# A change to a kernel

A Trainium2 kernel in Tile for eight cores. Each change is traced through the code before it is run; then its result is given, and at the end why.

## The inputs

From the reference program:

~~~python
D_MODEL = 1024
BATCH = 1
SEQ = 512
DEPTH = 2
N_HEADS = 16
HEAD_DIM = D_MODEL // N_HEADS
N_KV_HEADS = 4
GROUP = N_HEADS // N_KV_HEADS
ROT_DIM = HEAD_DIM // 4
ROPE_THETA = 500000.0
WINDOW = 128
BLOCK = 128
CONV_WIDTH = D_MODEL
CONV_K = 3
D_FF = -(-8 * D_MODEL // (3 * 256)) * 256
Q_W = N_HEADS * HEAD_DIM
KV_W = N_KV_HEADS * HEAD_DIM
IN_COLS = Q_W + 2 * KV_W + 3 * CONV_WIDTH + 2 * D_MODEL
RMS_EPS = 1e-6
NEG_INF = -1e30
kernel_name = "hybrid_gated_swa_shortconv_encoder"
_drawn_inputs = setup_float32
def setup_float32(seed: int = 0) -> dict:
    key = jax.random.key(0)
    ks = jax.random.split(key, 16)
    f32 = jnp.float32
    def nrm(k, shape, fan_in):
        return jax.random.normal(k, shape, f32) * (fan_in ** -0.5)
    def gain(k):
        return 1.0 + 0.05 * jax.random.normal(k, (DEPTH, D_MODEL), f32)
    return {
        "x": jax.random.normal(ks[0], (BATCH, SEQ, D_MODEL), f32),
        "g_pre_mix": gain(ks[1]),
        "w_in": nrm(ks[2], (DEPTH, D_MODEL, IN_COLS), D_MODEL),
        "attn_sink": 0.5 * jax.random.normal(ks[3], (DEPTH, N_HEADS), f32),
        "conv_w": nrm(ks[4], (DEPTH, CONV_K, CONV_WIDTH), CONV_K),
        "w_attn_proj": nrm(ks[5], (DEPTH, Q_W, D_MODEL), Q_W),
        "w_conv_proj": nrm(ks[6], (DEPTH, CONV_WIDTH, D_MODEL), CONV_WIDTH),
        "w_out": nrm(ks[7], (DEPTH, D_MODEL, D_MODEL), D_MODEL),
        "g_post_mix": gain(ks[8]),
        "g_pre_ffn": gain(ks[9]),
        "w_gate": nrm(ks[10], (DEPTH, D_MODEL, D_FF), D_MODEL),
        "w_up": nrm(ks[11], (DEPTH, D_MODEL, D_FF), D_MODEL),
        "w_down": nrm(ks[12], (DEPTH, D_FF, D_MODEL), D_FF),
        "g_post_ffn": gain(ks[13]),
    }
def setup_float32(seed=0):
    import zlib
    import numpy as np
    out = dict(_drawn_inputs(seed))
    spreads = {}
    factors = {'attn_sink': 8.0}
    for name, (base, spread) in spreads.items():
        noise = np.random.default_rng([zlib.crc32(name.encode()), seed]).standard_normal(out[name].shape)
        drawn = base * np.exp(spread * noise) if base else spread * noise
        out[name] = __import__('jax').numpy.asarray(drawn.astype(out[name].dtype))
    for name, factor in factors.items():
        out[name] = (out[name] * factor).astype(out[name].dtype)
    return out
def setup_inputs():
    return {k: jnp.asarray(v).astype(jnp.bfloat16) for k, v in setup_float32(0).items()}
~~~

## The kernel

This version passes the check below. Parts that the changes do not touch are left out, as marked.

~~~python
import re
import numpy as np
import ml_dtypes
from concourse import bass, mybir
_CORES = ("core_a", "core_b", "hbm")
AF = mybir.ActivationFunctionType
OP = mybir.AluOpType
BF = mybir.dt.bfloat16
F32 = mybir.dt.float32
I32 = mybir.dt.int32
G8 = [list(range(8))]
D = 1024
SEQ = 512
CH = 2
CW = SEQ // CH
NB = CW // 128
EPS = 1e-6
FK = 22
NF = 352
def input_shard_spec():
    c = _CORES
    return {
        "x": (None, None, c),
        "g_pre_mix": (None, c),
        "g_post_mix": (None, c),
        "g_pre_ffn": (None, c),
        "g_post_ffn": (None, c),
        "attn_sink": (None, c),
        "conv_w": (None, None, c),
        "w_attn_proj": (None, None, c),
        "w_conv_proj": (None, None, c),
        "w_out": (None, None, c),
        "w_gate": (None, None, c),
        "w_up": (None, None, c),
        "w_down": (None, None, c),
    }
def _consts():
    ident = np.eye(128, dtype=np.float32)
    i = np.arange(128)
    mask_prev = np.where(i[None, :] >= i[:, None], 0.0, -1e30)
    mask_next = np.where(i[None, :] <= i[:, None], 0.0, -1e30)
    swap = np.zeros((128, 128), np.float32)
    for h in range(2):
        for j in range(8):
            a, b = h * 64 + j, h * 64 + j + 8
            swap[a, b] = swap[b, a] = 1.0
    id2 = np.concatenate([np.eye(64), np.eye(64)], axis=1)
    sw2 = np.concatenate([swap[:64, :64], swap[:64, :64]], axis=1)
    dup = np.concatenate([np.concatenate([id2, sw2], axis=1), np.zeros((64, 256))], axis=0)
    return np.concatenate([ident, mask_prev, mask_next, swap, dup], axis=1).astype(ml_dtypes.bfloat16)
def _rope():
    pos = np.arange(SEQ, dtype=np.float32)
    ang = np.stack([pos * np.float32(500000.0 ** (-(2.0 * j) / 16.0)) for j in range(8)])
    cos = np.concatenate([np.cos(ang), np.cos(ang)])
    sin = np.concatenate([np.sin(ang), -np.sin(ang)])
    return np.concatenate([cos, sin], axis=1).astype(ml_dtypes.bfloat16)
NUDGE = {}
class Plan:
    LAT = {"PE": 0.2, "DVE": 0.13, "ACT": 0.15, "POOL": 0.13, "SP": 0.0}
    ENGINES = ("PE", "DVE", "ACT", "POOL", "SP")
    TICK = 3.4133
    PHASE = 1.73
    SHARED = "kv kv_0 q q_0 qkv rc rs kp kr vt vn xr xn1 xn3 xn4 xy xbc xR".split()
    bias = 8.0
    def __init__(self, slots):
        self.ops = []
        self.at = {}
        self.slots = slots
        self.filler = None
    def add(self, name, eng, dur, deps, emit, alloc=None, uses=(), dma=None, follows=()):
        assert name not in self.at, name
        self.at[name] = len(self.ops)
        m = re.match(r"(?:send[a-z]+)?([01i])([01])(.*)", name)
        lead = bool(m) and (m.group(2) == "0" or m.group(3) in self.SHARED)
        choice = dur if isinstance(dur, dict) else {eng: dur}
        self.ops.append(
            dict(
                name=name,
                choice=choice,
                two=isinstance(dur, dict),
                deps=list(deps),
                emit=emit,
                alloc=[] if alloc is None else (alloc if isinstance(alloc, list) else [alloc]),
                uses=list(uses),
                dma=dma,
                follows=list(follows),
                lead=lead,
            )
        )
    def prepare(self):
        ops = self.ops
        n = len(ops)
        self.pred = pred = [[self.at[d] for d in o["deps"]] for o in ops]
        self.maker = maker = {k: i for i, o in enumerate(ops) for _, k in o["alloc"]}
        self.users = {k: 0 for k in maker}
        for i, o in enumerate(ops):
            for k in o["uses"]:
                self.users[k] += 1
                if maker[k] not in pred[i]:
                    pred[i].append(maker[k])
        self.head = [[self.at[d] for d in o["follows"]] for o in ops]
        self.tail = [[] for _ in ops]
        self.succ = [[] for _ in ops]
        for i in range(n):
            for j in pred[i]:
                self.succ[j].append(i)
            for j in self.head[i]:
                self.tail[j].append(i)
        self.prio = prio = [0.0] * n
        left = [len(s) for s in self.succ]
        todo = [i for i in range(n) if not left[i]]
        while todo:
            i = todo.pop()
# ... lines 114 to 119 left out
            for j in pred[i]:
                left[j] -= 1
                if not left[j]:
                    todo.append(j)
    def order(self, nudge=()):
        ops, pred, succ, head, tail, maker = self.ops, self.pred, self.succ, self.head, self.tail, self.maker
        n = len(ops)
        prio = [p + self.bias * o["lead"] for p, o in zip(self.prio, ops)]
        for i, d in nudge:
            prio[i] += d
        missing = [len(p) + len(q) for p, q in zip(pred, head)]
        ready = {i: 0.0 for i in range(n) if not missing[i]}
        free = dict.fromkeys(self.ENGINES, 0.0)
        held = {c: [[0.0, None] for _ in range(k)] for c, k in self.slots.items()}
# ... lines 134 to 140 left out
        TICK, PHASE = self.TICK, self.PHASE
        def rate(k):
            if k not in streak:
                if cols.get(k - 1, 0.0) >= 3060:
                    streak[k] = rate_streak(k - 1) + 1
                else:
                    streak[k] = 0
            return (0.000833, 0.000417)[1] if streak[k] == 1 else (0.000833 if streak[k] == 0 else 0.000513)
        def rate_streak(k):
            rate(k)
            return streak[k]
        def matmul(t, c):
            while c > 0:
                k = int((t + PHASE) / TICK)
                r = rate(k)
                room = (k + 1) * TICK - PHASE - t
                m = min(c, room / r + 1e-6)
                cols[k] = cols.get(k, 0.0) + m
                t += m * r
                c -= m
            return t
        out = []
        for _ in range(n):
# ... lines 164 to 185 left out
            if e == "PE":
                gap = t - free["PE"]
                if self.filler and gap > 0.5:
# ... lines 189 to 192 left out
                    )
                    if f is not None:
                        g = free["PE"] + 0.05
                        while True:
# ... lines 197 to 206 left out
            x = fin + self.LAT[e]
            if o["dma"] is not None:
                s = max(fifo, t + {"POOL": 0.37, "SP": 1.2}[e])
                fifo = s + o["dma"]
# ... lines 211 to 222 left out
            for j in succ[i] + tail[i]:
                missing[j] -= 1
                if not missing[j]:
                    ready[j] = max([end[p] for p in pred[j]] + [begun[p] for p in head[j]])
            out.append((t, i, e))
# ... lines 228 to 234 left out
def kernel(tc, ins, outs):
    nc = tc.nc
    V, A, PE, SP = nc.vector, nc.scalar, nc.tensor, nc.sync
    ET = mybir.EngineType
# ... lines 239 to 242 left out
    T = {}
# ... lines 244 to 249 left out
    ):
        pid = SP.partition_id()
        def zt(key):
            t = T[key] = pz.tile([128, 2 * CW], F32, name="z")
            return t
        def st(key):
            t = T[key] = ps.tile([128, 512], F32, name="S")
            return t
        def mt(key):
            t = T[key] = pm.tile([128, CW], F32, name="sm")
            return t
        def wk(key, shape, dt, name, bufs=1):
            t = T[key] = work.tile(shape, dt, name=name, bufs=bufs)
            return t
        xin = keep.tile([128, 4, 128], BF, name="xin")
        cdram = nc.inline_tensor(_consts(), name="consts")
        cst = keep.tile([128, 768], BF, name="cst")
        rope = nc.inline_tensor(_rope(), name="rope")
        tab = keep.tile([128, 2, SEQ], BF, name="tab")
        ident = cst[:, 0:128]
        maskp = cst[:, 128:256]
        maskn = cst[:, 256:384]
        swap = cst[:, 384:512]
        id2 = cst[0:64, 512:640]
        sw2 = cst[0:64, 640:768]
        cos = tab[:, 0, :]
        sin = tab[:, 1, :]
        gv0 = keep.tile([2, 128], BF, name="gv0")
        gv = keep.tile([8, 128], BF, name="gv")
        gp1 = keep.tile([1, 4, 128], BF, name="gp1")
        sk1 = keep.tile([1, 4], BF, name="sk1")
        gt0 = keep.tile([128, 2], F32, name="gt0")
        gt = keep.tile([128, 8], F32, name="gt")
        gpost = keep.tile([128, 4, 128], F32, name="gpost")
        onesb = keep.tile([1, 128], BF, name="onesb")
        identf = keep.tile([128, 128], F32R, name="identf")
        sink = keep.tile([128, 4], F32, name="sink")
        nsink = keep.tile([128, 4], F32, name="nsink")
        xR = [keep.tile([128, NB, 128], F32R, name=f"xR{c}") for c in range(CH)]
        fill = keep.tile([128, 256], BF, name="fill")
        taps = keep.tile([128, 2, 3, 128], BF, name="taps")
        win = ins["w_in"]
        kvo = (pid // 2) * 64
        col = {
            "q": pid * 128,
            "k": kvo + 1024,
            "v": kvo + 1280,
            "cb": pid * 128 + 1536,
            "cc": pid * 128 + 2560,
            "cx": pid * 128 + 3584,
            "ga": pid * 128 + 4608,
            "gb": pid * 128 + 5632,
        }
        W = [dict(), dict()]
        for l in range(2):
            for n in ("q", "kv", "cc", "cx", "cb", "ga", "gb", "w_conv_proj", "w_attn_proj", "w_out"):
                W[l][n] = keep.tile([128, 8, 128], BF, name=f"w{l}{n}")
            for n in ("w_gate", "w_up"):
                W[l][n] = keep.tile([128, 8, NF], BF, name=f"w{l}{n}")
            W[l]["w_down"] = keep.tile([128, FK, 128], BF, name=f"w{l}down")
        def pieces(l, n, parts):
            def cut(dur, dst, src):
                step = 8 // parts
                return [
                    (dur / parts, dst[:, i * step : (i + 1) * step, :], src[:, i * step : (i + 1) * step, :])
                    for i in range(parts)
                ]
            if n in col:
                width = 64 if n in ("k", "v") else 128
                t = W[l]["kv"] if width == 64 else W[l][n]
                o = 64 if n == "v" else 0
                return cut(
# ... lines 322 to 341 left out
        def load(l, n, after, parts=1, depth=2):
            for i, (dur, dst, s) in enumerate(pieces(l, n, parts)):
                name = f"load{l}{n}{i}"
                def emit(dst=dst, s=s, prev=load.queue[-depth : 1 - depth]):
                    d = SP.dma_start(out=dst, in_=s)
                    for a in prev + after:
                        tc.add_manual_dep(
                            d.ins,
                            last[a].ins.name,
                            mybir.DependencyInfo(mybir.DependencyClass.Sync, mybir.DependencyReason.DATA),
                            reason="pace",
                        )
                    return d
# ... lines 355 to 357 left out
        load.queue = []
        last = {}
        def loaded(l, n):
            names = [o["name"] for o in plan.ops if o["name"].startswith(f"load{l}{n}") and o["name"][len(f"load{l}{n}"):].isdigit()]
            assert names, n
            return names
        bufs = {}
        for l in range(2):
            for c in range(CH):
                for n in ("x", "y", "o", "v", "m", "f"):
# ... lines 368 to 370 left out
                    else:
                        bufs[n, l, c] = bufs[n, 0, c] if l else keep.tile([128, k, CW], BF, name=f"r{n}{c}")
                for n in ("xs", "ms", "ys", "fs"):
                    bufs[n, l, c] = keep.tile([128, NB, 8, 2], F32, name=f"r{n}{l}{c}")
                    T[n, l, c] = keep.tile([128, NB, 2], F32, name=f"s{n}{l}{c}")
# ... lines 376 to 379 left out
        with tc.collective(replica_groups=G8, shared_outs=[b[:] for b in uniq], sems=n_sems) as cc:
            sems = list(cc.sems)
            def send_now(dst, src, pattern):
                s = sems.pop(0)
                inc = cc.remote_dma_broadcast_einops(
                    dst, src, remote_sem=s, repeat=pattern, sizes={"a": 16} if "a b" in pattern else None
                )
                return cc.wait_inc(s, inc, acquire=[dst])
            ROWS = "R (a b) c -> S (R a) b c"
            def send(name, deps, dst, src, pattern=ROWS, dur=1.456):
                add(name, "POOL", 0.37, deps, lambda: send_now(dst(), src(), pattern), dma=dur)
            def dve(name, dur, deps, f, **k):
                add(name, "DVE", dur, deps, f, **k)
            def act(name, dur, deps, f, **k):
                add(name, "ACT", dur, deps, f, **k)
            def pe(name, dur, deps, f, **k):
                add(name, "PE", dur, deps, f, **k)
            def rsqrt(k, recv):
                l, c, n = recv
                def red():
                    ms = wk(k + "ms", [128, NB], F32, "ms" + k[1:])
                    return V.tensor_reduce(
                        ms[:],
                        bufs[n, l, c][:].rearrange("p b r e -> p b (r e)"),
                        axis=mybir.AxisListType.X,
                        op=OP.add,
                    )
                dve(k + "r", 0.1, [f"send{n}{l}{c}"], red)
                def seed():
                    w = wk(k + "w", [128, NB], F32, "nw" + k[1:])
                    return V.tensor_scalar(
                        w[:].bitcast(I32),
                        T[k + "ms"][:].bitcast(I32),
                        -0.5,
                        float(0x5F3759DF),
                        op0=OP.mult,
                        op1=OP.add,
                    )
                def hh():
                    h = wk(k + "h", [128, NB], F32, "nh" + k[1:])
                    for b in range(NB):
                        w = T[k + "w"][:, b : b + 1]
                        r = V.scalar_tensor_tensor(
                            h[:, b : b + 1], w, T[k + "ms"][:, b : b + 1], w, op0=OP.mult, op1=OP.mult
                        )
                    return r
                def qq():
                    q = wk(k + "q", [128, NB], F32, "nq" + k[1:])
                    return V.scalar_tensor_tensor(
                        q[:], T[k + "h"][:], -10.0 / 3.0, T[k + "h"][:], op0=OP.add, op1=OP.mult
                    )
                def fin():
                    y = wk(k + "y", [128, NB], F32R, "ny" + k[1:])
                    return V.scalar_tensor_tensor(
                        y[:], T[k + "q"][:], 5.0, T[k + "w"][:], op0=OP.add, op1=OP.mult
                    )
# ... lines 436 to 441 left out
                def bc():
                    p = mt(k + "pb")
                    for b in range(NB):
                        i = PE.matmul(
                            p[:, b * 128 : (b + 1) * 128],
                            T[k + "y"][:, b : b + 1].broadcast_to([128, 128]),
                            identf[:],
                            start=True,
                            stop=True,
                        )
                    return i
# ... lines 453 to 468 left out
            def sums(k, src, scale, depss, n, l, c, uses=()):
                S = T[n, l, c]
# ... lines 471 to 500 left out
                def tr():
                    p = st(k + "xt")
                    for b in range(NB):
                        i = PE.matmul(p[:, b * 128 : (b + 1) * 128], src(b), idn, start=True, stop=True)
                    return i
# ... lines 506 to 565 left out
            def rows(t):
                return t[:, 0:CW].rearrange("p (b c) -> p b c", b=NB)
# ... lines 568 to 571 left out
                def pg():
                    t = wk(k + "pg", [128, NB, 128], F32, "pg" + k[1:])
                    return V.tensor_tensor(
                        t[:], rows(T[p]), gpost[:, gi, :].unsqueeze(1).broadcast_to([128, NB, 128]), op=OP.mult
                    )
                dve(k + "pg", 0.335, [f"gpost{gi // 2}", p, k + "s0", k + "s1"], pg, uses=[p])
                for b in range(NB):
                    def up(b=b):
                        if nxt is None and b == 0:
                            wk(k + "xo", [128, NB, 128], BF, "xo" + k[1:])
                        dst = xR[c] if nxt is not None else T[k + "xo"]
                        return V.scalar_tensor_tensor(
                            dst[:, b, :],
                            T[k + "pg"][:, b, :],
                            T[k + "y"][:, b : b + 1].bitcast(F32),
                            xR[c][:, b, :].bitcast(F32),
                            op0=OP.mult,
                            op1=OP.add,
                        )
# ... lines 591 to 601 left out
                        def store(b=b):
                            row = c * CW + b * 128
                            return SP.dma_start(
                                out=out[0, row : row + 128, :], in_=T["out", c][:, b, :, :].rearrange("p r c -> p (r c)")
                            )
# ... lines 607 to 612 left out
            def gain(n, l):
                return (gt0 if n == "pre_mix" else gt)[:, l : l + 1]
            def sp(name, dur, f, deps=()):
                add(name, "SP", 0.38, deps, f, dma=dur, follows=load.queue[-1:])
                load.queue.append(name)
            def ones():
                V.memset(fill[:], 0.0)
                return V.memset(onesb[:], 1.0)
            dve("fill0", 0.2, [], ones)
            def act0():
                A.activation(wk("act0", [1, 128], BF, "act0")[:], onesb[:], AF.Tanh)
                return A.dma_start(out=gv0[:], in_=ins["g_pre_mix"][:, :])
# ... lines 625 to 627 left out
            dve("init", 0.14, ["id"], lambda: V.tensor_copy(identf[:], ident))
            def sums0():
                for l in range(2):
                    for c in range(CH):
                        for n in ("xs", "ms", "ys", "fs"):
                            r = V.memset(T[n, l, c][:, :, 1:2], EPS / 8 * 64.0 / 9.0)
                return r
            dve("sums0", 0.2, [], sums0)
            def g_pe0():
                p = mt("pg0")
                return PE.matmul(p[:, 0:2], gv0[:], ident[0:2, 0:2], start=True, stop=True)
            pe("g_pe0", 2, ["act0", "id"], g_pe0, alloc=("pm", "pg0"))
            dve("gt0", 0.1, [], lambda: V.tensor_copy(gt0[:], T["pg0"][:, 0:2]), uses=["pg0"])
            def g_pe():
                p = mt("pg")
                return PE.matmul(p[:, 0:8], gv[:], ident[0:8, 0:8], start=True, stop=True)
            pe("g_pe", 8, ["gvl0", "gvl1", "id"], g_pe, alloc=("pm", "pg"))
            dve("gt", 0.1, [], lambda: V.tensor_copy(gt[:], T["pg"][:, 0:8]), uses=["pg"])
            def mk_taps():
                for l in range(2):
                    for i in range(3):
                        r = V.tensor_scalar(taps[:, l, i, :], ident, gt[:, 2 + 3 * l + i : 3 + 3 * l + i], None, op0=OP.mult)
                return r
            dve("taps", 1.0, ["gt"], mk_taps)
            for h in range(2):
                def gp_pe(h=h):
                    p = st(f"pg{h + 1}")
                    return PE.matmul(
                        p[:, 0:256],
                        onesb[:],
                        gp1[:, 2 * h : 2 * h + 2, :].rearrange("o l c -> o (l c)"),
                        start=True,
                        stop=True,
                    )
# ... lines 662 to 674 left out
                )
            def sk_pe():
                p = mt("psk")
                return PE.matmul(p[:, 0:4], onesb[:], sk1[:], start=True, stop=True)
            pe("sk_pe", 4, ["skl", "fill0"], sk_pe, alloc=("pm", "psk"))
            def sk():
                V.tensor_copy(sink[:], T["psk"][:, 0:4])
                return V.tensor_scalar(nsink[:], T["psk"][:, 0:4], -1.0, None, op0=OP.mult)
            dve("sink", 0.2, [], sk, uses=["psk"])
            def tab0():
                V.memset(tab[:, 0, :], 1.0)
                return V.memset(tab[:, 1, :], 0.0)
# ... lines 687 to 698 left out
            def held(f):
                def g():
                    d = f()
                    for a in ("i0xg", "i1xg"):
                        tc.add_manual_dep(
                            d.ins,
                            last[a].ins.name,
                            mybir.DependencyInfo(mybir.DependencyClass.Sync, mybir.DependencyReason.DATA),
                            reason="pace",
                        )
                    return d
                return g
# ... lines 711 to 751 left out
            def window(g):
                return max(0, g - 1), min(3, g + 1) + 1
            def layer(l):
                kr, vn, uu = f"{l}kr", f"{l}vn", f"{l}u"
                def shared():
                    wk(kr, [128, SEQ], BF, "kr")
                    wk(vn, [128, 4, 64], BF, "Vn")
                    u = wk(uu, [128, SEQ + 2], BF, "u")
                    V.memset(u[:, 0:1], 0.0)
                    return V.memset(u[:, SEQ + 1 : SEQ + 2], 0.0)
                dve(f"sh{l}", 0.14, ["01osb", "00cw", "01cw"] if l else [], shared)
                for c in range(CH):
                    first_half(l, c, kr, vn, uu)
                for c in range(CH):
                    second_half(l, c)
            def first_half(l, c, kr, vn, uu):
# ... lines 768 to 792 left out
                def R():
                    return T[k + "xR"]
                def qkv():
                    return V.tensor_tensor(
                        wk(k + "qkv", [128, 2, CW], BF, "qkv" + k[1:])[:],
                        T[k + "b0"][:].rearrange("p (h c) -> p h c", h=2),
                        R()[:].unsqueeze(1).broadcast_to([128, 2, CW]),
                        op=OP.mult,
                    )
# ... lines 802 to 814 left out
                def rot(n, half, m, a, b, dst):
                    def f():
                        p = st(k + n + "p")
                        PE.matmul(p[:, 0:CW], a, T[k + "rc"][0:m, half, :], start=True, stop=False)
                        return PE.matmul(p[:, 0:CW], b, T[k + "rs"][0:m, half, :], start=False, stop=True)
                    pe(k + n + "p", 512, [k + "rc", k + "rs"] + (["cst"] if l == 0 else []), f, alloc=("ps", k + n + "p"))
                    def g(e):
                        if e == "ACT":
                            return A.activation(dst(), T[k + n + "p"][:, 0:CW], AF.Copy)
                        return V.tensor_copy(dst(), T[k + n + "p"][:, 0:CW])
                    add(k + n + "r", None, {"ACT": 0.264, "DVE": 0.331}, [f"sh{l}"], g, uses=[k + n + "p"])
                rot("k", 0, 64, id2, sw2, lambda: T[kr][:, cs])
                rot("q", 1, 128, ident, swap, lambda: wk(k + "qr", [128, CW], BF, "qr" + k[1:])[:])
                def vt():
                    p = st(k + "vt")
                    for b in range(NB):
                        r = PE.matmul(
                            p[:, b * 64 : (b + 1) * 64],
                            T[k + "qkv"][64:128, 0, b * 128 : (b + 1) * 128],
                            ident[64:128, 64:128],
                            start=True,
                            stop=True,
                        )
                    return r
                pe(k + "vt", 128, [k + "qkv"], vt, alloc=("ps", k + "vt"))
                def vnb(e):
                    dst = T[vn][:, c * NB : (c + 1) * NB, :].rearrange("p b d -> p (b d)")
                    if e == "ACT":
                        return A.activation(dst, T[k + "vt"][:, 0:128], AF.Copy)
                    return V.tensor_copy(dst, T[k + "vt"][:, 0:128])
                add(k + "vn", None, {"ACT": 0.2, "DVE": 0.2}, [f"sh{l}"], vnb, uses=[k + "vt"])
                def ev(n, src, dep, other, dst):
                    dve(
                        k + n,
                        0.335,
                        [k + src] + dep,
                        lambda: V.tensor_tensor(dst(), T[k + src], other(), op=OP.mult),
                        uses=[banks[src]],
                    )
# ... lines 854 to 874 left out
                o = c * CW
                def cw():
                    p = st(k + "cw")
                    for i in range(3):
                        r = PE.matmul(
                            p[:, 0:CW], taps[:, l, i, :], T[uu][:, o + i : o + i + CW], start=(i == 0), stop=(i == 2)
                        )
                    return r
                pe(k + "cw", 768, ["taps", f"{l}0uu", f"{l}1uu"], cw, alloc=("ps", k + "cw"))
                dve(
# ... lines 885 to 887 left out
                    lambda: V.tensor_tensor(T[k + "cbr"][:], T[k + "cw"][:, 0:CW], T[k + "cbr"][:], op=OP.mult),
                    uses=[k + "cw"],
                )
                send(f"sendv{l}{c}", [k + "cv"], lambda: bufs["v", l, c][:], lambda: T[k + "cbr"][:])
                def gg():
                    t = wk(k + "gg", [128, 2, CW], BF, "gg" + k[1:])
                    return V.tensor_tensor(
                        t[:],
                        T[k + "b3"][:].rearrange("p (g c) -> p g c", g=2),
                        R()[:].unsqueeze(1).broadcast_to([128, 2, CW]),
                        op=OP.mult,
                    )
                dve(k + "gg", 0.6, [k + "ga", k + "gb", k + "xR"], gg, uses=[k + "b3"])
                act(
                    k + "tg",
                    0.52,
                    [k + "gg"],
                    lambda: A.activation(T[k + "gg"][:], T[k + "gg"][:], AF.Tanh, scale=0.5),
                )
                for b in range(NB):
# ... lines 908 to 913 left out
                    def cols(b=b):
                        if b == 0:
                            pass
                        wk(f"{k}a{b}mx", [128, 2], F32, f"mx{b}" + k[1:])
                        wk(f"{k}a{b}nm", [128, 2], F32, f"nm{b}" + k[1:])
                        wk(f"{k}a{b}den", [128, 2], F32, f"den{b}" + k[1:])
                        wk(f"{k}a{b}es", [128, 2], F32, f"es{b}" + k[1:])
                        wk(f"{k}a{b}rec", [128, 2], F32, f"rec{b}" + k[1:])
                    def sc(bs=bs, k0=k0, k1=k1, nk=nk, g=g, kb_=kb_):
                        p = [st(f"{kb_}{h}S") for h in range(2)]
                        for h in range(2):
                            hs = slice(h * 64, (h + 1) * 64)
                            r = PE.matmul(
                                p[h][:, 0 : nk * 128],
                                T[k + "qr"][hs, bs],
                                T[kr][hs, k0 * 128 : k1 * 128],
                                start=True,
                                stop=False,
# ... lines 932 to 945 left out
                    pe(
                        kb_ + "S",
                        128 * (nk + 2 * (nk - 1)) + 200,
                        [k + "qr"] + [x + "kr" for x in need],
                        sc,
                        alloc=[("ps", f"{kb_}{h}S") for h in range(2)],
                    )
                    for h in range(2):
                        i = f"{kb_}{h}"
                        def mx(i=i, h=h, nk=nk, cols=cols, kb_=kb_):
                            if h == 0:
                                cols()
                            return V.tensor_reduce(
                                T[kb_ + "mx"][:, h : h + 1],
                                T[i + "S"][:, 0 : nk * 128],
                                axis=mybir.AxisListType.X,
                                op=OP.max,
                            )
                        dve(i + "mx", 0.07 + 0.131 * nk, [f"{kb_}0mx"] if h else [], mx, uses=[i + "S"])
                        def ex(i=i, h=h, nk=nk, kb_=kb_):
                            P = wk(i + "P", [128, 384], BF, "P" + i[1:])
                            return A.activation(
                                P[:, 0 : nk * 128],
                                T[i + "S"][:, 0 : nk * 128],
                                AF.Exp,
                                scale=0.125,
                                bias=T[kb_ + "nm"][:, h : h + 1],
                                accum_out=T[kb_ + "den"][:, h : h + 1],
                            )
                        act(i + "P", 0.2 + 0.12 * nk, [kb_ + "nm"], ex, uses=[i + "S"])
                    dve(
                        kb_ + "nm",
                        0.08,
                        [f"{kb_}0mx", f"{kb_}1mx", "sink"],
                        lambda kb_=kb_: V.scalar_tensor_tensor(
                            T[kb_ + "nm"][:],
# ... lines 982 to 988 left out
                    dve(
# ... lines 990 to 992 left out
                        lambda kb_=kb_: V.tensor_tensor(
                            T[kb_ + "es"][:], T[kb_ + "nm"][:], sink[:, 2 * l : 2 * l + 2], op=OP.add
                        ),
                    )
# ... lines 997 to 1016 left out
                    for h in range(2):
                        i = f"{kb_}{h}"
                        def diag(e, i=i, h=h, kb_=kb_):
                            t = wk(i + "dg", [128, 128], BF, "dg" + i[1:])
                            r = T[kb_ + "rec"][:, h : h + 1]
                            if e == "ACT":
                                return A.activation(t[:], ident, AF.Copy, scale=r)
                            return V.tensor_scalar(t[:], ident, r, None, op0=OP.mult)
                        add(i + "dg", None, {"DVE": 0.163, "ACT": 0.2}, [kb_ + "rec"], diag)
                        def ptr(i=i, nk=nk):
                            p = st(i + "pt")
                            for j in range(nk):
                                js = slice(j * 128, (j + 1) * 128)
                                r = PE.matmul(p[:, js], T[i + "P"][:, js], T[i + "dg"][:], start=True, stop=True)
                            return r
                        pe(i + "pt", 128 * nk, [i + "dg", i + "P"], ptr, alloc=("ps", i + "pt"))
                        def ptc(e, i=i, nk=nk):
                            P = wk(i + "PT", [128, 384], BF, "PT" + i[1:])
                            if e == "ACT":
                                return A.activation(P[:, 0 : nk * 128], T[i + "pt"][:, 0 : nk * 128], AF.Copy)
                            return V.tensor_copy(P[:, 0 : nk * 128], T[i + "pt"][:, 0 : nk * 128])
                        add(i + "PT", None, {"ACT": 0.06 + 0.105 * nk, "DVE": 0.07 + 0.131 * nk}, [], ptc, uses=[i + "pt"])
                        def pv(i=i, h=h, bs=bs, k0=k0, nk=nk, first=(b == 0 and h == 0)):
                            if first:
                                st(k + "oT")
                            for j in range(nk):
                                r = PE.matmul(
                                    T[k + "oT"][h * 64 : (h + 1) * 64, bs],
                                    T[vn][:, k0 + j, :],
                                    T[i + "PT"][:, j * 128 : (j + 1) * 128],
                                    start=(j == 0),
                                    stop=(j == nk - 1),
                                )
                            return r
                        d = [i + "PT"] + [x + "vn" for x in need]
                        if b == 0 and h == 0:
                            pe(i + "pv", 128 * nk, d, pv, alloc=("ps", k + "oT"))
                        else:
                            pe(i + "pv", 128 * nk, d + [f"{k}a00pv"], pv, uses=[k + "oT"])
                act(
                    k + "osb",
                    0.264,
                    [f"{k}a{b}{h}pv" for b in range(NB) for h in range(2)],
                    lambda: A.activation(wk(k + "osb", [128, CW], BF, "osb" + k[1:])[:], T[k + "oT"][:, 0:CW], AF.Copy),
                    uses=[k + "oT"],
                )
                send(f"sendo{l}{c}", [k + "osb"], lambda: bufs["o", l, c][:], lambda: T[k + "osb"][:])
            def second_half(l, c):
                k = f"{l}{c}"
                for n, w, m, g in (("zc", "w_conv_proj", "m2", 1), ("za", "w_attn_proj", "m1", 0)):
                    src = bufs["v" if n == "zc" else "o", l, c]
                    mm(
                        k + n,
# ... lines 1070 to 1072 left out
                        lambda kk, src=src: src[:, kk, :],
                        [f"send{'v' if n == 'zc' else 'o'}{l}{c}"] + loaded(l, w),
                    )
                    dve(
                        k + m,
                        0.335,
                        [k + n, k + "tg"],
                        lambda n=n, m=m, g=g: V.scalar_tensor_tensor(
                            wk(k + m, [128, CW], BF, m + k[1:])[:],
                            T[k + "gg"][:, g, :],
                            1.0,
                            T[k + n],
# ... lines 1085 to 1089 left out
                dve(
                    k + "mi",
                    0.2,
                    [k + "m1", k + "m2"],
                    lambda: V.tensor_tensor(
                        T[k + "m1"][:], T[k + "m1"][:], T[k + "m2"][:], op=OP.add
                    ),
                )
                send(f"sendm{l}{c}", [k + "mi"], lambda: bufs["m", l, c][:], lambda: T[k + "m1"][:])
                rowmm(k + "mp", [8], W[l]["w_out"], bufs["m", l, c], [[f"sendm{l}{c}"] + loaded(l, "w_out")])
                xdep = [f"xR{c}"] if l == 0 else []
                post(k + "m", l, c, l, "ms", ("y", l, gain("pre_ffn", l)), xdep)
                pre_scale(k + "y", (l, c, "ys"), False)
                yb = bufs["y", l, c]
                for j in range(3):
# ... lines 1105 to 1107 left out
                    for half, (n, w) in enumerate((("g", "w_gate"), ("u", "w_up"))):
# ... lines 1109 to 1117 left out
                        dve(
                            kj + n + "r",
                            0.335,
                            [kj + "g", kj + "u", k + "yR"],
                            lambda n=n, kj=kj, m=m: V.tensor_tensor(
                                wk(kj + n + "r", [128, CW], BF, f"f{n}r" + kj[1:])[0:m, :],
                                T[kj + n][0:m, :],
                                T[k + "yR"][0:m, :],
                                op=OP.mult,
                            ),
# ... lines 1128 to 1140 left out
                        [kj + "gr", kj + "ur"],
                        lambda kj=kj, m=m: V.tensor_tensor(
                            T[kj + "ur"][0:m, :],
                            T[kj + "gr"][0:m, :],
                            T[kj + "ur"][0:m, :],
                            op=OP.mult,
                        ),
                    )
                    dve(
                        kj + "f",
                        0.335,
                        [kj + "a", kj + "t"],
                        lambda kj=kj, m=m: V.scalar_tensor_tensor(
                            T[kj + "ur"][0:m, :],
                            T[kj + "t"][0:m, :],
                            1.0,
                            T[kj + "ur"][0:m, :],
                            op0=OP.add,
                            op1=OP.mult,
                        ),
                    )
                    send(
                        f"sendf{l}{c}{j}",
                        [kj + "f"],
                        lambda j=j, nb=nb: bufs["f", l, c][:, 8 * j : 8 * j + nb, :],
                        lambda kj=kj, m=m: T[kj + "ur"][0:m, :],
                        dur=1.456 if j < 2 else 1.092,
                    )
                rowmm(
                    k + "fp",
                    [8, 8, 6],
                    W[l]["w_down"],
                    bufs["f", l, c],
                    [[f"sendf{l}{c}{j}"] + loaded(l, "w_down") for j in range(3)],
                )
                post(k + "f", l, c, 2 + l, "fs", ("x", 1, gain("pre_mix", 1)) if l == 0 else None, [])
            for n in ("k", "v", "q", "cc", "cx", "cb", "ga", "gb"):
                load(1, n, [], 2 if n in ("k", "v") else 4, 3)
            for n in ("w_conv_proj", "w_attn_proj", "w_out"):
                load(1, n, [], 2, 3)
            for n, depth in (("w_gate", 3), ("w_up", 3), ("w_down", 8)):
                load(1, n, [], 4, depth)
            layer(0)
            layer(1)
            def filler():
                p = pz.tile([128, 2 * CW], F32, name="z")
                return PE.matmul(p[:, 0:CW], fill[:, 0:128], fill[:], start=True, stop=True)
            plan.filler = dict(name="fill", emit=filler, two=False)
            with tc.manual_schedule(engines={ET.PE, ET.Activation, ET.DVE, ET.Pool, ET.SP}):
                plan.prepare()
                for o, e in plan.order([(plan.at[k], d) for k, d in NUDGE.items()]):
                    last[o["name"]] = o["emit"](e) if o["two"] else o["emit"]()
~~~

## The check

Each version is built for the chip and then run in the instruction-level simulator with its race detector on. The run must end, and the outputs must be finite and agree with the reference within bounds. A version can fail by a data race, a semaphore race, a deadlock, NaN or inf, wrong values, a read of memory that it has not written, or a refusal by the build. The simulator fills memory that was never written with NaN and refuses most reads of bytes that still belong to an earlier tile. Tile gives a tile its slot at its first write; tiles of one tag take their slots in the order in which the code first writes them, while other ready work may be reordered; a deadlock over slots is found when the kernel is built. The race detector takes semaphore waits and drains, with what follows from them, as order. Queue order serves between TensorE's matmuls and transposes, except in the row-tile case below; on another engine it does not order a compute instruction's write after an earlier compute instruction's read, whatever the distance. It also counts as data races, when nothing orders them, two engines on one PSUM bank and 32-partition quadrant, reads included; two matmuls from different row tiles of one tiling mode into one bank and quadrant; and two Pool instructions in which different Q7 cores both read or both write the same 16 partitions, the cores being counted from each operand's start partition. A wait on an engine's compute instruction covers its earlier compute instructions. Most reads of SBUF or PSUM bytes last written under another tensor's name are refused, padding included.

## Change 1, to the kernel above

~~~diff
--- before.py
+++ after.py
@@ -54,14 +54,129 @@
     cos = np.concatenate([np.cos(ang), np.cos(ang)])
     sin = np.concatenate([np.sin(ang), -np.sin(ang)])
     return np.concatenate([cos, sin], axis=1).astype(ml_dtypes.bfloat16)
-NUDGE = {}
+NUDGE = {
+    "fill0": -10, "act0": 3.25, "xin": -7.5, "id": 16.25, "init": 3, "sums0": 0.75, "g_pe0": 58, "gt0": -5.5,
+    "g_pe": 5.25, "gt": 2.5, "taps": -2.75, "gp_pe0": 34.75, "gpost0": -1, "gp_pe1": 6.25, "gpost1": 65.5,
+    "sk_pe": -20, "sink": 11, "tab0": 8.25, "load0k0": -20, "load0v0": 9.25, "tab1": -8.25, "tab2": 6.25,
+    "load0q0": -0.25, "cst": 32, "skl": -22.5, "gvl0": 25.75, "gvl1": -1.5, "i0tr": 21.75, "i0xg": -5,
+    "sendx00": -11.25, "i0s0": -31.5, "i0s1": -31, "sendxs00": 3.5, "xR0": -10.5, "i1tr": -18.5, "i1xg":
+    -11.25, "sendx01": -10.5, "i1s0": 3, "i1s1": 13.75, "sendxs01": -20, "xR1": -47.5, "load0cc0": 9,
+    "load0cx0": 11.75, "load0cb0": 7.75, "load0gb0": -4.25, "gpl0": 16.25, "gpl1": 5.25, "load0w_conv_proj0":
+    -9.5, "load0w_attn_proj0": -20.25, "load0w_out0": 0.5, "load0w_out1": 2.25, "load0w_gate0": 1.5,
+    "load0w_gate1": -3.5, "load0w_gate3": -1.25, "load0w_up0": -15.75, "load0w_up1": -8, "load0w_up2": 0.75,
+    "load0w_up3": -10.25, "load0w_down0": -29.75, "load0w_down1": 2.25, "load0w_down2": -10.75,
+    "load0w_down3": 2.25, "load0w_down4": -13.5, "load0w_down5": -3.5, "load0w_down6": -4, "load0w_down7":
+    0.25, "load0w_down8": 1.5, "load0w_down9": -21.25, "load0w_down10": -18.25, "load0w_down11": -23.75,
+    "load0w_down12": -26.5, "load0w_down13": 22.75, "load0w_down14": -3.5, "load0w_down15": 6.5, "load1k0":
+    -7.75, "load1k1": -18, "load1v0": 3.5, "load1v1": -4.25, "load1q0": -5.5, "load1q1": 7, "load1q3": -13.75,
+    "load1cc0": 5.25, "load1cc1": 9, "load1cc2": -5.5, "load1cc3": 28.5, "load1cx0": -58.25, "load1cx1": -1.5,
+    "load1cx2": 3, "load1cx3": 2, "load1cb0": -3.25, "load1cb1": 1.25, "load1cb2": 4, "load1cb3": 6.75,
+    "load1ga0": 4.5, "load1ga1": -1.75, "load1ga2": 7.25, "load1ga3": -38, "load1gb0": 6.25, "load1gb1": -8.5,
+    "load1gb2": -5.25, "load1gb3": 6.25, "load1w_conv_proj0": -21.5, "load1w_conv_proj1": 5.25,
+    "load1w_attn_proj0": 7, "load1w_attn_proj1": 8.75, "load1w_out0": 14.25, "load1w_out1": 50.5,
+    "load1w_gate0": 17.75, "load1w_gate1": -0.25, "load1w_gate2": 14.5, "load1w_gate3": 9.75, "load1w_up0": 5,
+    "load1w_up1": 36.75, "load1w_up2": -1.25, "load1w_up3": 9, "load1w_down0": 9, "load1w_down1": 9,
+    "load1w_down2": 9, "load1w_down3": -16.75, "load1w_down4": 15, "load1w_down5": 2, "load1w_down6": 16,
+    "load1w_down7": 21.25, "load1w_down8": -11.5, "load1w_down9": 10.5, "load1w_down10": 9, "load1w_down11":
+    9.25, "load1w_down12": 9, "load1w_down13": 9, "load1w_down14": 4.25, "load1w_down15": 6.5, "sh0": -3.25,
+    "00xr": 3, "00xn1": -4.5, "00xn3": -6, "00xn4": -13.75, "00xy": -23.75, "00xbc": -0.25, "00xR": -10,
+    "00xR2": -11.25, "00kv_0": 0.5, "00kv": 5, "00q_0": 3.75, "00q": 5.25, "00cc_0": -12, "00cc": -2,
+    "00cx_0": -12.75, "00cx": 6.5, "00cb": -15, "00ga_0": 11.25, "00ga": -13, "00gb_0": -59.25, "00gb": 26.25,
+    "00qkv": -7, "00rc": -23.5, "00rs": -22.75, "00kp": 11.5, "00qp": -32.5, "00qr": -6.25, "00vt": 6, "00vn":
+    1, "00ccr": -6, "00uu": 43.75, "00cbr": -22.75, "00cw": -14, "sendv00": 5.5, "00gg": -9.25, "00tg": 15.5,
+    "00a0S": 23, "00a00mx": -0.25, "00a00P": -25.5, "00a01P": 13.75, "00a0nm": -8.25, "00a0es": 11.5,
+    "00a0den": 4, "00a0rec": 9, "00a00dg": -9.5, "00a00pt": 7.75, "00a00PT": -0.75, "00a00pv": -2.25,
+    "00a01dg": -24.25, "00a01pt": 17, "00a01PT": -17.75, "00a01pv": -2, "00a1S": 6.25, "00a10mx": 17.25,
+    "00a10P": 4.25, "00a11P": 15, "00a1sm": 9.75, "00a1es": -7.5, "00a1den": 4.5, "00a1rec": -5.75, "00a10dg":
+    14.75, "00a10pt": 11.5, "00a10PT": -7.25, "00a10pv": -14.5, "00a11dg": -9.5, "00a11pt": 24.75, "00a11PT":
+    -51.5, "00a11pv": 29, "00osb": 3.25, "sendo00": -2.75, "01xn1": 13.25, "01xn4": 9.75, "01xy": -3.25,
+    "01xbc": 4, "01xR": -4.25, "01xR2": 15.5, "01kv_0": 2.25, "01kv": 32.5, "01q_0": -72, "01q": -6.25,
+    "01cc_0": -95.25, "01cc": -9.75, "01cx_0": 8.5, "01cx": -4.25, "01cb_0": -10.5, "01cb": -20.25, "01ga_0":
+    -129.25, "01ga": -6.25, "01gb_0": 54.25, "01qkv": -0.75, "01rc": -7.5, "01rs": 4, "01kr": -6.5, "01qp":
+    -22, "01qr": -10, "01vt": 4.25, "01vn": 11.25, "01ccr": -7.25, "01uu": -3.75, "01cbr": -2.5, "01cw":
+    -26.25, "01cv": -21.25, "sendv01": -1.5, "01tg": -51.75, "01a0S": 12.5, "01a00mx": 2, "01a00P": 1.5,
+    "01a01mx": -17.5, "01a01P": 1, "01a0nm": 3.75, "01a0sm": 47.5, "01a0es": 2, "01a0den": -2.25, "01a0rec":
+    10.5, "01a00pt": 2.5, "01a00PT": -4.25, "01a00pv": 19, "01a01dg": 7.25, "01a01pt": 0.5, "01a01PT": -1,
+    "01a01pv": 4.75, "01a1S": -37.25, "01a10mx": -19.25, "01a10P": 30, "01a11mx": 6.25, "01a11P": 1, "01a1nm":
+    1, "01a1es": -1, "01a1den": -17.5, "01a1rec": 22, "01a10dg": 36.5, "01a10pt": 2.75, "01a10PT": 5.5,
+    "01a10pv": -6.5, "01a11dg": -4.25, "01a11pt": 13.25, "01a11PT": -6, "01a11pv": 7.75, "01osb": -8.25,
+    "sendo01": -17.5, "00zc_0": 13.5, "00zc": -1.75, "00m2": -6.25, "00za_0": 41.75, "00za": 21.25, "sendm00":
+    -51, "00mp": -3.5, "00ms0": -8.25, "sendms00": -1.5, "00mr": 0.5, "00mn1": -5, "00mn3": 19.25, "00mn4":
+    -19.75, "00my": -11.25, "00mpg": -27.5, "00mx1": 7, "00mntr": 3.25, "00mnxg": -1, "sendy00": 2.25,
+    "00mns0": -1.5, "00mns1": 3, "sendys00": -14.25, "00yr": 31.25, "00yn1": 7.75, "00yn3": 16.75, "00yn4":
+    46.5, "00yy": -0.5, "00ybc": 39.25, "00yR": 7.75, "00j0g_0": 4.75, "00j0g": -58.25, "00j0gr": 2.5,
+    "00j0u_0": -35.5, "00j0u": -17.25, "00j0t": -1.25, "00j0a": 6.25, "00j0f": 20.5, "sendf000": -19.25,
+    "00j1g_0": -74.25, "00j1g": -13, "00j1gr": 0.75, "00j1u_0": 7, "00j1u": 30.25, "00j1ur": -24, "00j1t":
+    -35.25, "00j1a": 12, "00j1f": 9.25, "sendf001": -34.75, "00j2g_0": 23, "00j2g": -1.25, "00j2gr": 1,
+    "00j2u_0": -29.5, "00j2u": 2.5, "00j2ur": -16.75, "00j2t": -44.25, "00j2a": -4, "00j2f": 5.75, "sendf002":
+    -1, "00fp_0": 14.5, "00fp_1": -3.25, "00fp": 9.5, "00fs0": -7, "00fs1": 8.25, "sendfs00": -20.5, "00fr":
+    0.25, "00fn1": 7, "00fn3": 0.25, "00fn4": -6.25, "00fy": 22.75, "00fpg": 8.75, "00fx0": 19, "00fx1": 2.75,
+    "00fntr": 6.75, "sendx10": 26.5, "00fns0": 4.5, "00fns1": 8.25, "sendxs10": 24, "01zc_0": 8, "01zc":
+    -25.5, "01m2": -3.75, "01za_0": -14.75, "01za": -16, "01m1": 8.25, "01mi": -11, "sendm01": -2.25, "01mp":
+    -3.5, "01ms0": -14.75, "01ms1": 4.25, "sendms01": -4, "01mr": 13.25, "01mn3": 23, "01mn4": 8.25, "01my":
+    1.25, "01mpg": 3.75, "01mx0": 4, "01mx1": -4.75, "01mntr": 4.5, "01mnxg": -8.75, "sendy01": 4.25,
+    "01mns0": -24.5, "01mns1": -2.75, "sendys01": -1.75, "01yr": 13, "01yn1": 8.25, "01yn3": 3.5, "01yy": -4,
+    "01ybc": 19, "01yR": 27.5, "01j0g_0": -8.75, "01j0g": -30.75, "01j0gr": 2, "01j0u_0": -8, "01j0u": 0.75,
+    "01j0ur": 15.75, "01j0t": -41, "01j0a": -6.25, "01j0f": 0.75, "sendf010": -9, "01j1g_0": 14, "01j1g":
+    -11.25, "01j1gr": 17.75, "01j1u_0": -1.75, "01j1u": -7.75, "01j1ur": -23, "01j1t": 4.5, "01j1a": -8.5,
+    "01j1f": 2.25, "sendf011": -8.75, "01j2g_0": -12, "01j2g": -25.5, "01j2u_0": -10.5, "01j2u": 15.25,
+    "01j2ur": -2.5, "01j2t": -1.25, "01j2a": -8.75, "01j2f": -0.75, "sendf012": -4.25, "01fp_0": 13.25,
+    "01fp_1": 9.25, "01fp": -0.25, "01fs0": 3, "01fs1": -3.5, "sendfs01": -13, "01fr": 2.75, "01fn1": -6,
+    "01fn3": -0.5, "01fn4": 2, "01fy": 21.75, "01fpg": -25, "01fx0": -50.25, "01fx1": 4.75, "01fntr": -9.25,
+    "01fnxg": 14.25, "sendx11": -9.25, "01fns1": 7.25, "sendxs11": -31.5, "sh1": -5.25, "10xr": 13.5, "10xn1":
+    -23.25, "10xn3": -3.25, "10xn4": 0.5, "10xy": -35, "10xbc": -7.5, "10xR": -12.75, "10xR2": -4.25,
+    "10kv_0": 30.5, "10kv": 30, "10q_0": 10.75, "10q": 2, "10cc_0": -10, "10cc": -24, "10cx_0": 3.5, "10cx":
+    -3.75, "10cb_0": -9.25, "10cb": 10, "10ga_0": 0.25, "10ga": 11.5, "10gb_0": -49, "10gb": -27.25, "10qkv":
+    4.25, "10rc": 22.5, "10rs": -25.25, "10kp": -31.75, "10qp": 40.25, "10qr": -5.5, "10vt": 0.5, "10vn":
+    -7.75, "10uu": 43.5, "10cbr": 4.75, "10cv": -4, "sendv10": 9, "10gg": 5, "10a0S": -19.5, "10a00mx": -7.5,
+    "10a00P": 26.25, "10a01mx": 12, "10a01P": 0.5, "10a0nm": -5.25, "10a0sm": 4, "10a0es": -50.75, "10a0den":
+    -0.25, "10a0rec": -2.5, "10a00dg": -14.25, "10a00pt": -0.25, "10a00PT": 0.25, "10a00pv": 10.75, "10a01dg":
+    5.5, "10a01pt": -5.75, "10a01PT": -1.5, "10a01pv": 3.5, "10a10mx": -30.75, "10a10P": -34.25, "10a11mx":
+    22.25, "10a11P": 2, "10a1nm": -4, "10a1sm": 27.75, "10a1es": 1.25, "10a10dg": 6, "10a10pt": -30,
+    "10a10PT": -15.5, "10a10pv": -4, "10a11dg": 6.5, "10a11pt": 1.25, "10a11PT": -9.25, "10a11pv": 4.5,
+    "10osb": -24.75, "sendo10": 5, "11xr": 26, "11xn1": 23, "11xn3": -2, "11xn4": 10.75, "11xy": 3.25, "11xR":
+    61.5, "11xR2": 27.75, "11kv_0": 8.5, "11kv": 58.25, "11q_0": 78.5, "11q": 11, "11cc_0": -44, "11cc": -55,
+    "11cx_0": 20.25, "11cx": -1.25, "11cb_0": -72.25, "11cb": 15.5, "11ga_0": -36.75, "11ga": -4.25, "11gb_0":
+    -24.75, "11gb": 2, "11rc": 16, "11rs": 5, "11kp": 9.75, "11kr": 9.25, "11qp": -93, "11qr": 9, "11vt":
+    34.75, "11vn": 5.75, "11ccr": 15.5, "11uu": 11.75, "11cbr": 3.5, "11cw": -11.5, "11cv": -1.5, "sendv11":
+    -24.75, "11gg": 6, "11tg": -2, "11a0S": 7.75, "11a00mx": 9.25, "11a00P": -4.75, "11a01mx": -2.25,
+    "11a01P": 1.75, "11a0nm": 0.25, "11a0sm": 10.25, "11a0es": 40.25, "11a0den": -3.75, "11a0rec": -17,
+    "11a00dg": 18.25, "11a00pt": 0.25, "11a00PT": 31.75, "11a00pv": -25.75, "11a01dg": 19.5, "11a01pt": 14.75,
+    "11a01PT": 5.25, "11a01pv": 2.25, "11a1S": 2.5, "11a10mx": 5, "11a10P": 19.5, "11a11mx": 0.75, "11a11P":
+    0.25, "11a1nm": -0.25, "11a1sm": 16, "11a1den": 3.5, "11a1rec": 27.25, "11a10dg": -4.75, "11a10pt": 8.5,
+    "11a10PT": -0.25, "11a10pv": 10.25, "11a11dg": -5.25, "11a11pt": 11.75, "11a11PT": -2.25, "11a11pv":
+    14.75, "11osb": -8, "sendo11": -13.5, "10zc_0": 6.75, "10zc": 6.5, "10m2": -18.75, "10za_0": -18.75,
+    "10za": -13.75, "10m1": 24.5, "10mi": 43, "sendm10": 6, "10mp": 12.75, "10ms0": 3.25, "10ms1": 2.25,
+    "sendms10": -7.5, "10mr": 5.5, "10mn1": -6.25, "10mn3": 2.25, "10mn4": -10, "10my": 38.75, "10mpg": 2.25,
+    "10mx0": -4.5, "10mx1": 2.5, "10mntr": -0.25, "10mnxg": -12.25, "sendy10": -12.75, "10mns0": -6.75,
+    "10mns1": -19.25, "sendys10": -2, "10yr": -8.75, "10yn1": -4.25, "10yn3": -14.5, "10yn4": -2.75, "10yy":
+    4.25, "10ybc": 16.5, "10j0g_0": -3, "10j0g": -19, "10j0gr": 6, "10j0u_0": -39.25, "10j0u": 7, "10j0ur":
+    -13.5, "10j0t": 4.25, "10j0a": 5, "10j0f": 0.25, "sendf100": -5, "10j1g_0": -25.25, "10j1g": 14.5,
+    "10j1gr": -16.75, "10j1u_0": -2.25, "10j1u": -6, "10j1ur": -4, "10j1t": -7.5, "10j1a": -1.75, "10j1f":
+    -8.5, "sendf101": -16.25, "10j2g_0": -0.25, "10j2g": 2.75, "10j2gr": 6.5, "10j2u_0": 3.75, "10j2u": -30,
+    "10j2ur": -2, "10j2t": -1.5, "10j2a": 8, "10j2f": -25, "sendf102": -9.75, "10fp_0": -2.5, "10fp_1": 23.5,
+    "10fp": -5, "10fs0": -1, "10fs1": 14.5, "sendfs10": 0.25, "10fr": -8.75, "10fn1": -1.75, "10fn3": 0.75,
+    "10fn4": -5.25, "10fy": -17.25, "10fpg": 5, "10fx0": 26.75, "10fx1": 8.75, "sendout100": -15.75,
+    "store00": 23, "sendout101": 30.75, "store01": -21.5, "11zc_0": 28.5, "11zc": 19.5, "11m2": -16.75,
+    "11za_0": -12, "11za": 10.75, "11m1": 39, "11mi": 7.25, "sendm11": -21.5, "11mp": 14.5, "11ms0": 5.5,
+    "11ms1": 23, "sendms11": -39.25, "11mr": 5.75, "11mn1": -17.75, "11mn3": -18.75, "11mn4": 2.75, "11mpg":
+    0.75, "11mx0": 4.25, "11mx1": 16.25, "11mntr": 2.75, "11mnxg": 3, "sendy11": -1.25, "11mns0": -5.75,
+    "11mns1": -7.5, "sendys11": 12.75, "11yr": -3.75, "11yn3": 4, "11yn4": -2.5, "11ybc": 5, "11yR": -3.75,
+    "11j0g_0": 26, "11j0g": 22, "11j0gr": 34.75, "11j0u_0": -16.5, "11j0u": -1.5, "11j0ur": -4.25, "11j0t":
+    2.25, "11j0a": 33.75, "11j0f": -0.75, "sendf110": -34.75, "11j1g_0": 13.75, "11j1g": 18, "11j1gr": -6.5,
+    "11j1u_0": 28.25, "11j1u": 28, "11j1ur": 28.75, "11j1t": 17.5, "11j1a": 2.25, "11j1f": 17, "sendf111":
+    -14.75, "11j2g_0": -110.75, "11j2g": 20.75, "11j2gr": -2, "11j2u_0": 9, "11j2u": -8.25, "11j2ur": -21.5,
+    "11j2t": 1, "11j2a": 7.75, "11j2f": -0.25, "sendf112": -15.25, "11fp_0": 11, "11fp_1": 33.5, "11fs0": 6.5,
+    "11fs1": -0.75, "sendfs11": 4.75, "11fr": 15.75, "11fn3": 31, "11fn4": -20.5, "11fy": -8.25, "11fx0": 6,
+    "11fx1": 9.5, "sendout110": -12.25, "store10": 4, "sendout111": -15.75, "store11": -4,
+}
 class Plan:
     LAT = {"PE": 0.2, "DVE": 0.13, "ACT": 0.15, "POOL": 0.13, "SP": 0.0}
     ENGINES = ("PE", "DVE", "ACT", "POOL", "SP")
     TICK = 3.4133
     PHASE = 1.73
     SHARED = "kv kv_0 q q_0 qkv rc rs kp kr vt vn xr xn1 xn3 xn4 xy xbc xR".split()
-    bias = 8.0
+    bias = 4.0
     def __init__(self, slots):
         self.ops = []
         self.at = {}
@@ -1183,6 +1298,8 @@
             layer(0)
             layer(1)
             def filler():
+                if "fill0" not in last:
+                    return None
                 p = pz.tile([128, 2 * CW], F32, name="z")
                 return PE.matmul(p[:, 0:CW], fill[:, 0:128], fill[:], start=True, stop=True)
             plan.filler = dict(name="fill", emit=filler, two=False)
~~~

### Trace

1. The hunks in order. Hunk one replaces `NUDGE = {}` with a table of names and offsets; it names planned operations and touches no tile itself. It also changes `bias = 8.0` to `4.0`, a term in `prio`. Hunk two puts `if "fill0" not in last: return None` ahead of the filler's `z` tile and matmul. No shape, address, tag, semaphore count or operand changes. Emission order on the engines changes, and with it slot reuse.

2. What can a nudge do? `plan.order([(plan.at[k], d) ...])` turns each name into an index, and `for i, d in nudge: prio[i] += d` adds it. `missing = [len(p) + len(q) ...]` still counts all `deps`, `uses` makers and `follows`, and `ready` starts with those whose count is 0. After a placement, `for j in succ[i] + tail[i]: missing[j] -= 1` admits successors. With fill0 at -10, 01ga_0 at -129.25 and 11q_0 at +78.5, an operation still enters `ready` only at count 0. The numbers reorder ready work and remove no edge. The picking code is partly left out.

3. Does every key exist? Printed constructors give `fill0`, `taps`, `sh0`, `sendv00`, `00a0S`, `01a11PT`, `00osb`, `sendf112` and `00mpg`. Layer 1 loads `q` in 4 parts (`load1q0`, `load1q3` fit) and `w_out` in 2 (`load1w_out1` fits). `load1w_down15` would need 16 names where the call says 4 parts; `pieces` and the rest of `load` are partly left out, and the unbroken run 0 to 15 in both layers does not show a mismatch. No printed line contradicts a key.

4. Can the pacing dependency look up a name not yet emitted? `load`'s emit reads `last[a]` for `prev + after`, where `prev=load.queue[-depth:1-depth]` names at most one older queue entry. The printed `sp` gives `follows=load.queue[-1:]`, which chains queue entries; the matching line in `load` is left out. Under such a chain `load1w_down0` cannot pass its predecessor despite +9. `held` reads `last["i0xg"]` and `last["i1xg"]`; its callers are left out.

5. The filler. Filler matmuls read `fill[:, 0:128]` and `fill[:]`, written only by `ones()` in `fill0`. With `fill0` at -10, a PE gap may come before it. Before the change such a filler would read unwritten SBUF. Now `last[o["name"]]` is set only after `fill0`'s emit has returned, so the test is true until the memset is in the program; later fillers get a Tile RAW edge. A skipped filler stores `last["fill"] = None`; printed dependency emitters use load names or `i0xg`/`i1xg`, none of them `fill`. Skipping also creates no `z` tile, so no slot is left unwritten. This one closes.

6. Are constants written before use under the new order? `sk_pe` lists `fill0`; `g_pe0` lists `act0` and `id`; `taps` lists `gt`; `cw` lists `taps`; `nm` lists `sink`; `pg` lists `gpost`. `act0` reads `onesb` from `fill0`, and its add line is left out, so that edge cannot be read. `vt` reads `ident` with dependency only `qkv`; that passes through projections and `xR`, whose roots are left out, and `id` is raised by 16.25.

7. Python tile creation order. `cols()` creates `mx`, `nm` and the rest in head 0's `mx`, and head 1 has `[f"{kb_}0mx"] if h`. So 01a11mx at +6.25 cannot pass 01a10mx at -19.25. `oT` is created by a00pv, and the other pv operations carry `d + [f"{k}a00pv"]`; 00a11pv at +29 still waits for 00a00pv. `up` creates `xo` at b = 0 only; 11fx1 gets 9.5 against 6 for 11fx0. The `deps` of `up` are in left-out lines 591 to 601, so the printed text neither shows nor denies that order.

8. Single-slot tags shared by layers. `gg0` is first written by 00gg and read by 00m1 and 00m2. 10gg needs layer 1's x, which follows 00f, sendf00j, sendm00 and 00mi, and 00mi lists m1 and m2. So every layer 0 reader is emitted before the second tile's first write. The same chain covers `qr`, `P`, `PT` and `osb` through 00osb, sendo00 and 00za. It covers `ms`, `nw` and `ny` as the norms of one chunk follow one another.

9. The tiles spanning chunks: `kr`, `Vn` and `u`. `sh1` lists 01osb, 00cw and 01cw, which covers both readers of `u` before its new memsets. 10kr and 10vn need sh1 and chunk 0's whole layer 0, so 00's and 01's attention are finished. 11kr needs sh1 and chunk 1's layer 0; is 00's attention forced before it? No printed edge says so directly, since 01osb does not depend on 00a1S. For trouble, 00a1S would have to stay unplaced while 01's projections, FFN and down matmul all ran. Its inputs, 00qr and the kr copies, are also ahead of 01's scores, and it has +6.25 against 01a1S's -37.25. That inversion is possible only on paper.

10. PSUM. `sc` puts its two heads (rows 0 to 63 and 64 to 127) into separate `st` tiles, hence separate banks. `pv` uses K = 128 and finishes each j-loop inside one operation, so a reordered neighbour's `start=True` meets no open group in `oT`; the Trainium skill states that such a start clears bits and not data. `rot` and `cw` likewise hold a whole group in one emit. Slots are followed through `alloc` and `uses`, and the plan cannot give a bank out unreleased as far as printed.

11. Remote buffers reused by layer: `bufs["v",1,c]` is `bufs["v",0,c]`. Can sendv10 land while a peer still reads for 00zc? A sender reaches it only after x from all peers for layer 1, and each peer sends that after its 00fp, which follows its 00m2 and hence 00zc. Buffer f is protected by the same exchange, as sendx10 follows 00fp. Data dependence orders these, not priorities. Semaphores are popped one per send in emission order; every core runs the same program, so the pairing holds.

12. Weighing. The change is a reordering inside an unchanged graph, plus a guard the reordering needs. The riskiest access is the filler's read of `fill` ahead of `fill0`, closed by `if "fill0" not in last`. Remaining doubt lies in edges in left-out lines (act0 on fill0, fx1 on fx0) and in the 11kr slot, none shown to fail. The forecast is a pass.

Verdict before the run: it passes the check (chance of passing: 85 in 100).

### Result

The version passed the check.

## Why change 1 passed

A near version read memory that it had not written, or went out of bounds:

~~~text
concourse.bass_interp.WorkerFailure: Worker process crashed during simulation: 1 (exit code 1), 3 (exit code 1), 4 (exit code 1), 5 (exit code 1), 7 (exit code 1), 8 (exit code 1)
Worker 1 raised RuntimeError: Attempt to read data for sbuf tensor fill_127 (id: 22) accessed memory that's uninitialized
(The other workers' errors are in this exception's `raised`, and on stderr.)
~~~

From that version to this one:

~~~diff
--- before.py
+++ after.py
@@ -1299,4 +1299,6 @@
             layer(1)
             def filler():
+                if "fill0" not in last:
+                    return None
                 p = pz.tile([128, 2 * CW], F32, name="z")
                 return PE.matmul(p[:, 0:CW], fill[:, 0:128], fill[:], start=True, stop=True)
~~~

The new table moves `prio` only; `order` still admits an operation when `missing[j]` reaches zero, so planned readers stay behind the writers that their `deps` and `uses` name. The filler is outside that graph. It is put in where `self.filler and gap > 0.5` on PE, and the printed code gives it no dependency, while it reads `fill[:, 0:128]` and `fill[:]`, whose only writer is `V.memset(fill[:], 0.0)` inside `fill0`.

Its safety therefore rested on emission order. With the new table, `"fill0": -10` among it, and no guard, a PE gap is filled before `fill0` has been emitted. Tile then sees a read with no earlier write and adds no wait.

The near version shows this: worker 1 stopped on `sbuf tensor fill_127`, "accessed memory that's uninitialized". It differs only by the two lines `if "fill0" not in last: return None`. Since `last[o["name"]]` is assigned after the emit returns, the guard holds back every filler until the memset is in the program, and later ones get a read-after-write dependency.

The deciding rule, a read needs a write emitted earlier, comes from the code and the message. In the passing kernel before the change, empty `NUDGE` and `bias = 8.0` likely placed `fill0` ahead of the first filler; the picking lines are left out.

On a chip. No chip run of this version is shown, and a pass in the simulator leaves that open.

The trace in hindsight. Step 5 decided it: the filler has no edge to `fill0`, and the guard supplies the order. Its sentence "Before the change such a filler would read unwritten SBUF" holds of a filler placed ahead of `fill0`, as in the near version; the earlier kernel passed with no guard, so no such filler ran there. Step 3 says "`load1w_down15` would need 16 names where the call says 4 parts" and leaves it open; `plan.at[k]` would raise KeyError for an absent name, so the pass shows that all keys exist. Steps 4, 6 and 7 rested on left-out lines, and the slot argument in step 9 on priorities, with no printed edge that forces the order. Step 9 also puts `00qr` ahead of 01's scores, which the printed code does not show: `sc` lists `k + "qr"`, the `qr` of its own chunk. The pass settles for the simulator the doubts over `act0`, `fx1` and the 11kr slot.

To carry over. When priorities in a list scheduler change, look for emitted work that lies outside its dependency graph, such as a filler, and check that each buffer it reads is written earlier in emission order.
